# A change to a kernel

A Trainium2 kernel in Tile for eight cores. Each change is traced through the code before it is run; then its result is given, and at the end why.

## The inputs

From the reference program:

~~~python
D_MODEL = 1024
BATCH = 1
SEQ = 1024
DEPTH = 2
CHUNK = 64
N_AB = (DEPTH + 1) // 2
N_C = DEPTH // 2
RMS_EPS = 1e-6
RG_WIDTH = D_MODEL
RG_BLOCKS = 16
RG_BLOCK = RG_WIDTH // RG_BLOCKS
RG_CONV = 4
RG_C = 8.0
HG_HEADS = 8
HG_DK = D_MODEL // HG_HEADS
HG_DV = D_MODEL // HG_HEADS
HG_KW = HG_HEADS * HG_DK
HG_VW = HG_HEADS * HG_DV
AB_SPLITS = (RG_WIDTH, RG_WIDTH, HG_KW, HG_KW, HG_VW, HG_VW)
AB_IN = sum(AB_SPLITS)
AB_OUT = RG_WIDTH + HG_VW
RW_HEAD = 64
RW_HEADS = D_MODEL // RW_HEAD
RW_WIDTH = RW_HEADS * RW_HEAD
RW_DECAY_LORA = 64
RW_AAA_LORA = 64
RW_GN_EPS = 64e-5
kernel_name = "hybrid_rglru_hgrn2_rwkv7_trunk"
_first_inputs = setup_float32
_narrow_inputs = setup_float32
~~~

The reference program's inputs, by name, type and shape, before any split over the cores:

~~~text
x: bfloat16 [1, 1024, 1024]
pre_norm: bfloat16 [2, 1024]
post_norm: bfloat16 [2, 1024]
ab_w_in: bfloat16 [1, 1024, 6144]
ab_w_out: bfloat16 [1, 2048, 1024]
rg_conv_w: bfloat16 [1, 4, 1024]
rg_conv_b: bfloat16 [1, 1024]
rg_w_a: bfloat16 [1, 16, 64, 64]
rg_b_a: bfloat16 [1, 1024]
rg_w_x: bfloat16 [1, 16, 64, 64]
rg_b_x: bfloat16 [1, 1024]
rg_lambda: bfloat16 [1, 1024]
hg_lower_bounds: bfloat16 [3, 1024]
hg_out_norm: bfloat16 [1, 128]
rw_mu: bfloat16 [1, 6, 1024]
rw_w_in: bfloat16 [1, 4, 1024, 1024]
rw_w_out: bfloat16 [1, 1024, 1024]
rw_w0: bfloat16 [1, 1024]
rw_w1: bfloat16 [1, 1024, 64]
rw_w2: bfloat16 [1, 64, 1024]
rw_a0: bfloat16 [1, 1024]
rw_a1: bfloat16 [1, 1024, 64]
rw_a2: bfloat16 [1, 64, 1024]
rw_k_k: bfloat16 [1, 1024]
rw_k_a: bfloat16 [1, 1024]
rw_r_k: bfloat16 [1, 16, 64]
rw_ln_w: bfloat16 [1, 1024]
rw_ln_b: bfloat16 [1, 1024]
~~~

## The kernel

This version passes the check below. Parts that the changes do not touch are left out, as marked.

~~~python
import math
from contextlib import ExitStack
import numpy as np
import concourse.bass as bass
from concourse import mybir
from concourse.libnrt import PhysicalAddress, get_dma_mask_from_physical, logical_to_physical_core_id
CORES = ("core_a", "core_b", "hbm")
BF = mybir.dt.bfloat16
F32 = mybir.dt.float32
AF = mybir.ActivationFunctionType
OP = mybir.AluOpType
AX = mybir.AxisListType
RG = [list(range(8))]
LN_HALF = math.log(0.5)
DECAY = math.exp(-0.5)
def input_shard_spec():
    ch = CORES
    return {
        "x": (None, ch, None),
        "rg_conv_w": (None, None, ch), "rg_conv_b": (None, ch), "rg_b_a": (None, ch),
        "rg_b_x": (None, ch), "rg_lambda": (None, ch), "hg_lower_bounds": (None, ch),
        "rw_w0": (None, ch), "rw_a0": (None, ch), "rw_k_k": (None, ch), "rw_k_a": (None, ch),
        "rw_ln_w": (None, ch), "rw_ln_b": (None, ch), "rg_w_a": (None, ch, None, None),
        "rg_w_x": (None, ch, None, None), "rw_r_k": (None, ch, None),
        "rw_w2": (None, None, ch), "rw_a2": (None, None, ch),
    }
# ... lines 27 to 44 left out
DBG = None
def phys_of(arm, logical):
    return PhysicalAddress.from_phys(logical_to_physical_core_id(logical, arm.node_id_4, trn_type="TRN2"), node_id=arm.node_id_4)
def send_mask(arm, src, dst):
    return get_dma_mask_from_physical(*(logical_to_physical_core_id(c, arm.node_id_4, trn_type="TRN2") for c in (src, dst)))
def kernel(tc, ins, outs):
# ... lines 51 to 62 left out
    with st:
        P = st.enter_context(tc.sbuf_pool(name="persist", bufs=1))
        st.enter_context(stp)
        st.enter_context(stb)
        st.enter_context(st1)
        st.enter_context(st2)
        PS = stp.enter_context(tc.psum_pool(name="ps", bufs=1))
        WB = stb.enter_context(tc.sbuf_pool(name="weights", bufs=1))
        W = st1.enter_context(tc.sbuf_pool(name="work1", bufs=1, side="right"))
        cnt = [0]
        def T(pool, shape, dt, tag, bufs=1):
            cnt[0] += 1
            return pool.tile(shape, dt, name=f"{tag}_{cnt[0]}", tag=tag, bufs=bufs)
        def PJ():
            return T(PS, [128, 2, 512], F32, "pj", 2)
        def MM(dt=F32):
            return T(PS, [128, 512 if dt == F32 else 1024], dt, "mm", 4)
        def FT(n=1024):
            return T(W, [128, n], F32, "F", 5)
        def BT(n=1024):
            return T(W, [128, n], BF, "B", 9)
        def flat(ps):
            return ps[:].rearrange("p h f -> p (h f)")
        def v3(t, j=128):
            return t[:].rearrange("p (c j) -> p c j", j=j)
        def fl(t):
            return t[:].rearrange("p a b -> p (a b)")
        def dump(ap):
            t = T(P, [128, 1024], BF, "dump", 1)
            ve.tensor_copy(out=t[:], in_=ap)
            sy.dma_start(out=outs[0][0, 128 * ndump[0]:128 * ndump[0] + 128, :], in_=t[:])
            ndump[0] += 1
        EX = {n: T(P, [128, 8, 128], BF, "ex_" + n) for n in ("hr", "orr", "hid", "k", "r", "v", "g", "y")}
        EX["halo"] = T(P, [8, 1024], BF, "ex_halo")
        xT = T(WB, [128, 4, 8, 2, 128], BF, "big0")
        stc = ExitStack()
        st.enter_context(stc)
        cc = stc.enter_context(tc.collective(replica_groups=RG, shared_outs=[t[:] for t in EX.values()] + [xT[:]], sems=len(EX) + 4))
        sem_of = dict(zip(EX, cc.sems))
        def exchange(nm, src, **pat):
            dst = EX[nm]
            n = cc.remote_dma_broadcast_einops(dst[:], src, remote_sem=sem_of[nm], **pat)
            cc.wait_inc(sem_of[nm], n, acquire=[dst[:]])
            return dst
        def gather_x(j, src):
            sem = cc.sems[len(EX) + j]
            n = cc.remote_dma_broadcast_einops(xT[:, j], src, remote_sem=sem, repeat="R p k f -> S p R k f")
            cc.wait_inc(sem, n, acquire=[xT[:, j]])
        def a2a(nm, src):
            return exchange(nm, src[:], rearrange="R p S f -> S p R f")
        sync_dep = mybir.DependencyInfo(mybir.DependencyClass.Sync, mybir.DependencyReason.DATA)
        nosync_dep = mybir.DependencyInfo(mybir.DependencyClass.NoSync, mybir.DependencyReason.DATA)
        paced = []
        def paced_load(dst, src, n):
            k = 8 // n
            for q in range(n):
                d = sy.dma_start(out=dst[:, k * q:k * q + k, :], in_=src[:, k * q:k * q + k, :])
                if len(paced) > 1:
                    tc.add_manual_dep(d.ins, paced[-2].ins.name, sync_dep, reason="bounded prefetch")
                paced.append(d)
        x0 = T(P, [128, 1024], BF, "x0")
        sy.dma_start(out=x0[:], in_=ins["x"][0])
        C = T(P, [128, C_END], BF, "C")
# ... lines 126 to 129 left out
        def load_w(s):
            src = ins["ab_w_in"][0][:, bass.ds(pid * 128 + 1024 * s, 128)].rearrange("(k p) n -> p k n", p=128)
            return sy.dma_start(out=wi[:, :, s, :], in_=src)
# ... lines 133 to 139 left out
        def small(c0, n, src, t=spb):
            sy.dma_start(out=t[:, c0:c0 + n], in_=src)
# ... lines 142 to 185 left out
        def load_wr(m, tag):
            wr[m] = T(WB, [128, 8, 1024], BF, tag)
            paced_load(wr[m], ins["rw_w_in"][0, m].rearrange("(k p) d -> p k d", p=128), 4)
# ... lines 189 to 192 left out
        def col(c):
            return sp[:, c:c + 1]
# ... lines 195 to 200 left out
        def D1(c):
            return sc[:, c:c + 1]
# ... lines 203 to 210 left out
        man = ExitStack()
        st.enter_context(man)
        man.enter_context(tc.manual_schedule(engines={mybir.EngineType.Activation}))
        def lnexp():
            ac.preload_act_table_set("natural_log_exp_and_others")
        def silutanh():
            ac.preload_act_table_set("silu_and_others")
# ... lines 218 to 235 left out
        tc.add_manual_dep(late.ins, last.ins.name, sync_dep, reason="x first")
# ... lines 237 to 266 left out
        def proj_part(ps, sec, ks):
            for k in ks:
                for h in range(2):
                    pe.matmul(ps[:, h, :], lhsT=wi[:, k, sec, :], rhs=xT[:, k // 2, 4 * h:4 * h + 4, k % 2, :], start=(k == 0), stop=(k == 7))
        manpe = ExitStack()
        st.enter_context(manpe)
        manpe.enter_context(tc.manual_schedule(engines={mybir.EngineType.PE}))
        ps_f, ps_q = PJ(), PJ()
        proj_part(ps_f, 3, range(0, 2))
# ... lines 276 to 282 left out
        H = [slice(0, 512), slice(512, 1024)]
# ... lines 284 to 301 left out
        def split_exp(Gv, n, j):
            d = FT()
            dv = d[:].rearrange("p (c e j) -> p c e j", e=2, j=j)
            ref = Gv[:, :, 0, j - 1:j].to_broadcast([128, n, j])
            po.tensor_tensor(out=dv[:, :, 0, :], in0=ref, in1=Gv[:, :, 0, :], op=OP.subtract)
            po.tensor_tensor(out=dv[:, :, 1, :], in0=Gv[:, :, 1, :], in1=ref, op=OP.subtract)
            e = BT()
            ac.activation(out=e[:], in_=d[:], func=AF.Exp)
            return e
        def kq(e, j):
            o = BT()
            ov, ev = (t[:].rearrange("p (c e j) -> p c e j", e=2, j=j) for t in (o, e))
            kv, qv = (t[:].rearrange("p (c e j) -> p c e j", e=2, j=j) for t in (k1, qs))
            ve.tensor_tensor(out=ov[:, :, 0, :], in0=ev[:, :, 0, :], in1=kv[:, :, 0, :], op=OP.mult)
            ve.tensor_tensor(out=ov[:, :, 1, :], in0=ev[:, :, 1, :], in1=qv[:, :, 1, :], op=OP.mult)
            return o
# ... lines 318 to 339 left out
        KT = T(W, [128, 8, 128], BF, "KT")
# ... lines 341 to 362 left out
        V = T(W, [128, 8, 128], BF, "V")
# ... lines 364 to 390 left out
        U = T(W, [128, 8, 128], BF, "U")
        for g in range(2):
# ... lines 393 to 397 left out
            for t in ts:
                if t == 0:
                    ve.tensor_copy(out=U[:, 0, :], in_=zs[t])
                else:
                    lastu = ve.scalar_tensor_tensor(out=U[:, t, :], in0=U[:, t - 1, :], scalar=aend[:, t:t + 1], in1=zs[t], op0=OP.mult, op1=OP.add)
        hgm = C[:, C_HG:C_HG + 128].unsqueeze(1).to_broadcast([128, 4, 128])
# ... lines 404 to 417 left out
        tc.add_manual_dep(hsc.ins, lastu.ins.name, nosync_dep, reason="state chain first")
# ... lines 419 to 423 left out
        H = [slice(0, 512), slice(512, 1024)]
# ... lines 425 to 451 left out
        X = st2.enter_context(tc.sbuf_pool(name="work2", bufs=1, reuse_waits="tile", side="right"))
# ... lines 453 to 463 left out
        def F2(n=1024):
            return T(X, [128, n], F32, "F2", 1)
        def B2(n=1024):
            return T(X, [128, n], BF, "B2", 16)
# ... lines 468 to 476 left out
        for h in range(2):
            for k in range(8):
                pe.matmul(pm[h][:], lhsT=hr[:, k, :], rhs=wo[0][:, k, 512 * h:512 * h + 512], start=(k == 0), stop=False)
        for h in range(2):
            for k in range(8):
                pe.matmul(pm[h][:], lhsT=orr[:, k, :], rhs=wo[1][:, k, 512 * h:512 * h + 512], start=False, stop=(k == 7))
        wro = T(P, [128, 8, 1024], BF, "big2")
        paced_load(wro, ins["rw_w_out"][0].rearrange("(k p) d -> p k d", p=128), 4)
        H = [slice(0, 512), slice(512, 1024)]
        def rms2(srcs, c0):
            for h in range(2):
                jk = B2()
                ac.activation(out=jk[:, H[h]], in_=srcs[h], func=AF.Square, accum_out=D1(c0 + h))
            ve.tensor_tensor(out=D1(c0 + 2), in0=D1(c0), in1=D1(c0 + 1), op=OP.add)
            ac.activation(out=D1(c0 + 2), in_=D1(c0 + 2), func=AF.Ln, scale=1.0 / 1024, bias=D1(eps6))
            ac.activation(out=D1(c0 + 2), in_=D1(c0 + 2), func=AF.Exp, scale=-0.5)
            return D1(c0 + 2)
        pmw = F2()
        for h in range(2):
            ve.tensor_tensor(out=pmw[:, H[h]], in0=pm[h][:], in1=rows[:, 0, H[h]], op=OP.mult)
        r1 = rms2([pm[0][:], pm[1][:]], 32)
        x1 = T(P, [128, 1024], F32, "x1")
        x1w = B2()
        u1 = T(X, [128, 1024], BF, "u1")
        for h in range(2):
            ve.scalar_tensor_tensor(out=x1[:, H[h]], in0=pmw[:, H[h]], scalar=r1, in1=x0[:, H[h]], op0=OP.mult, op1=OP.add)
        ve.tensor_tensor(out=x1w[:, H[0]], in0=x1[:, H[0]], in1=rows[:, 1, H[0]], op=OP.mult)
        r2 = rms2([x1[:, H[0]], x1[:, H[1]]], 36)
        po.tensor_tensor(out=x1w[:, H[1]], in0=x1[:, H[1]], in1=rows[:, 1, H[1]], op=OP.mult)
        ve.tensor_scalar(out=u1[:], in0=x1w[:], scalar1=r2, scalar2=None, op0=OP.mult)
        hrow = exchange("halo", u1[127:128, :], repeat="R p f -> S (R p) f")
        pd, pu = [MM(), MM()], [MM(), MM()]
        dmat = C[:, C_D:C_D + 128]
        uT, dT = T(X, [128, 1024], BF, "uT"), T(X, [128, 1024], BF, "dT")
        for rhs, pp, dst, eng in ((dmat, pd, dT, ve), (ident, pu, uT, ac)):
            for h in range(2):
                for k in range(4):
                    pe.matmul(pp[h][:, 128 * k:128 * k + 128], lhsT=u1[:, 512 * h + 128 * k:512 * h + 128 * k + 128], rhs=rhs, start=(k == 0), stop=(k == 3))
                if eng is ac:
                    ac.activation(out=dst[:, H[h]], in_=pp[h][:], func=AF.Copy)
                else:
                    ve.tensor_copy(out=dst[:, H[h]], in_=pp[h][:])
        def mix(m, eng):
            t = B2()
            eng.tensor_tensor(out=t[:], in0=dT[:], in1=mu[:, m].rearrange("p a b -> p (a b)"), op=OP.mult)
            eng.tensor_tensor(out=t[:], in0=t[:], in1=uT[:], op=OP.add)
            c0 = v3(t)[:, :, 0]
            eng.tensor_tensor(out=c0, in0=c0, in1=fix[:, m, :], op=OP.add)
            return t
        silutanh()
        ph = MM()
        for k in range(8):
            pe.matmul(ph[:, 0:128], lhsT=wl[:, k, :], rhs=uT[:, 128 * k:128 * k + 128], start=(k == 0), stop=False)
        for k in range(8):
            pe.matmul(ph[:, 0:128], lhsT=wlm[:, k, :], rhs=dT[:, 128 * k:128 * k + 128], start=False, stop=False)
        phal = MM()
        for k in range(8):
            pe.matmul(phal[:, k:k + 1], lhsT=hrow[:, 128 * k:128 * k + 128], rhs=hal[:], start=True, stop=True)
        hcol = T(X, [128, 8], BF, "hcol")
        fix = T(X, [128, 4, 8], F32, "fix")
        ve.tensor_copy(out=hcol[:], in_=phal[:, 0:8])
        ve.tensor_tensor(out=fix[:], in0=muc[:, 0:4, :], in1=phal[:, 0:8].unsqueeze(1).to_broadcast([128, 4, 8]), op=OP.mult)
        for k in range(8):
            pe.matmul(ph[:, 0:1], lhsT=wlm[:, k, :], rhs=hcol[:, k:k + 1], start=False, stop=(k == 7))
        hid = T(X, [128, 128], BF, "hidt")
        ac.activation(out=hid[0:64, :], in_=ph[0:64, 0:128], func=AF.Tanh)
        ac.activation(out=hid[64:128, :], in_=ph[64:128, 0:128], func=AF.Copy)
        hf = fl(exchange("hid", hid[:], repeat="R p f -> S p R f"))
        mixes = {m: mix(m, ve) for m in (1, 3, 0, 2)}
        def send(nm, src):
            return cc.remote_dma_broadcast_einops(EX[nm][:], src[:], remote_sem=sem_of[nm], rearrange="R p S f -> S p R f")
        def recv(nm, n):
            cc.wait_inc(sem_of[nm], n, acquire=[EX[nm][:]])
            return EX[nm]
        def snd():
            return T(X, [128, 8, 128], BF, "snd", 2)
        def proj_piece(m, pp, s_):
            o = slice(128 * (s_ % 4), 128 * (s_ % 4) + 128)
            for k in range(8):
                pe.matmul(pp[s_ // 4][:, o], lhsT=wr[m][:, k, 128 * s_:128 * s_ + 128], rhs=mixes[m][:, 128 * k:128 * k + 128],
                          start=(k == 0 and s_ % 4 == 0), stop=(k == 7 and s_ % 4 == 3))
        def proj_half(m, pp, h):
            for k in range(8):
                pe.matmul(pp[:], lhsT=mixes[m][:, 128 * k:128 * k + 128], rhs=wr[m][:, k, 512 * h:512 * h + 512], start=(k == 0), stop=(k == 7))
        mandv = ExitStack()
        st.enter_context(mandv)
        mandv.enter_context(tc.manual_schedule(engines={mybir.EngineType.DVE}))
        pj = PJ()
        pk = [pj[:, 0, :], pj[:, 1, :]]
        sk = snd()
        for s_ in range(6):
            proj_piece(1, pk, s_)
        ac.activation(out=fl(sk)[:, H[0]], in_=pk[0], func=AF.Copy)
        thz = T(X, [128, 8, 129], F32, "thz")
        po.memset(thz[:, :, 0:1], 0.0)
        tha = B2()
        for h in range(2):
            pz = MM()
            pe.matmul(pz[:], lhsT=w2[0:64, :], rhs=hf[0:64, H[h]], start=True, stop=True)
            ac.activation(out=thz[:, 4 * h:4 * h + 4, 1:129], in_=pz[:].rearrange("p (c t) -> p c t", t=128), func=AF.Tanh, scale=0.5, bias=D1(14))
        pas = [MM(), MM()]
        for h in range(2):
            pe.matmul(pas[h][:], lhsT=w2[64:128, :], rhs=hf[64:128, H[h]], start=True, stop=True)
        for s_ in range(6, 8):
            proj_piece(1, pk, s_)
        ac.activation(out=fl(sk)[:, H[1]], in_=pk[1], func=AF.Copy)
        nk = send("k", sk)
        for h in range(2):
            ac.activation(out=tha[:, H[h]], in_=pas[h][:], func=AF.Tanh, scale=0.5, bias=D1(15))
        lnexp()
        Rc = T(X, [128, 8, 129], F32, "Rc")
        ac2 = T(X, [128, 2, 8], F32, "ac2")
        alr = T(X, [128, 8], F32, "alr")
        kp, hb, ksq, rn, kk = B2(), B2(), B2(), F2(), B2()
        def dscan(h):
            t4 = slice(4 * h, 4 * h + 4)
            ve.tensor_scalar(out=thz[:, t4, 1:129], in0=thz[:, t4, 1:129], scalar1=1.0, scalar2=None, op0=OP.add)
            ve.tensor_tensor_scan(out=fl(Rc)[:, 516 * h:516 * h + 516], data0=rm129[:, 516 * h:516 * h + 516],
                                  data1=fl(thz)[:, 516 * h:516 * h + 516], initial=0.0, op0=OP.mult, op1=OP.add)
        def dcentre(h):
            t4 = slice(4 * h, 4 * h + 4)
            ve.tensor_copy(out=ac2[:, 0, t4], in_=Rc[:, t4, 64])
            ve.tensor_tensor(out=Rc[:, t4], in0=Rc[:, t4], in1=ac2[:, 0, t4].unsqueeze(2).to_broadcast([128, 4, 129]), op=OP.subtract)
        dscan(0)
        dcentre(0)
        ve.tensor_scalar(out=kp[:], in0=tha[:], scalar1=D1(16), scalar2=D1(17), op0=OP.mult, op1=OP.add)
        dscan(1)
        ve.tensor_scalar(out=hb[:], in0=tha[:], scalar1=0.5, scalar2=0.5, op0=OP.mult, op1=OP.add)
        sg = snd()
        pg = [MM(), MM()]
        for h in range(2):
            proj_half(3, pg[h], h)
        rck = recv("k", nk)
        kr = fl(rck)
        for h in range(2):
            ve.tensor_tensor(out=ksq[:, H[h]], in0=kr[:, H[h]], in1=kr[:, H[h]], op=OP.mult)
            po.tensor_tensor(out=kp[:, H[h]], in0=kp[:, H[h]], in1=kr[:, H[h]], op=OP.mult)
        dcentre(1)
        pns = [MM(), MM()]
        for h in range(2):
            pe.matmul(pns[h][:], lhsT=blkk[:], rhs=ksq[:, H[h]], start=True, stop=True)
            ve.tensor_scalar(out=rn[:, H[h]], in0=pns[h][:], scalar1=1e-24, scalar2=None, op0=OP.max)
        EA, ER, EI = B2(), B2(), B2()
        def ei(h):
            t4 = slice(4 * h, 4 * h + 4)
            ac.activation(out=v3(EI)[:, t4], in_=Rc[:, t4, 1:129], func=AF.Exp, scale=0.5 * DECAY)
        def ea(h):
            t4 = slice(4 * h, 4 * h + 4)
            ac.activation(out=v3(EA)[:, t4], in_=Rc[:, t4, 0:128], func=AF.Exp, scale=-0.5 * DECAY)
        def rnorm(h):
            ac.activation(out=rn[:, H[h]], in_=rn[:, H[h]], func=AF.Ln, scale=1e9)
            ac.activation(out=rn[:, H[h]], in_=rn[:, H[h]], func=AF.Exp, scale=-0.5, bias=D1(lnhk))
        ac.activation(out=fl(sg)[:, H[0]], in_=pg[0][:], func=AF.Copy)
        ei(0)
        ea(0)
        ac.activation(out=fl(sg)[:, H[1]], in_=pg[1][:], func=AF.Copy)
        ng = send("g", sg)
        rnorm(0)
        rnorm(1)
        ei(1)
        ea(1)
        ac.activation(out=v3(ER), in_=Rc[:, :, 1:129], func=AF.Exp, scale=-0.5 * DECAY)
        SC = T(WB, [128, 8, 2, 4, 128], BF, "big0")
        BB = T(WB, [128, 8192], BF, "big1")
        AR = BB[:, 0:2048].rearrange("p (t a j) -> p t a j", t=8, a=2)
        Bt, Kt, BtT, KtT, vt = (BB[:, 2048 + 1024 * i:3072 + 1024 * i].rearrange("p (t j) -> p t j", t=8) for i in range(5))
        yg = BB[:, 7168:8192]
        for h in range(2):
            t4 = slice(4 * h, 4 * h + 4)
            po.tensor_tensor(out=Kt[:, t4], in0=v3(kp)[:, t4], in1=v3(EI)[:, t4], op=OP.mult)
        for h in range(2):
            t4 = slice(4 * h, 4 * h + 4)
            ve.tensor_tensor(out=hb[:, H[h]], in0=hb[:, H[h]], in1=EI[:, H[h]], op=OP.mult)
            ve.scalar_tensor_tensor(out=kk[:, H[h]], in0=kr[:, H[h]], scalar=col(S_KK), in1=rn[:, H[h]], op0=OP.mult, op1=OP.mult)
            ve.tensor_tensor(out=AR[:, t4, 0, :], in0=v3(kk)[:, t4], in1=v3(EA)[:, t4], op=OP.mult)
            ve.tensor_tensor(out=Bt[:, t4], in0=v3(hb)[:, t4], in1=v3(kk)[:, t4], op=OP.mult)
        mandv.close()
        ve.tensor_tensor(out=ac2[:, 1, 0:7], in0=Rc[:, 0:7, 128], in1=ac2[:, 0, 1:8], op=OP.add)
        ac.activation(out=alr[:, 0:7], in_=ac2[:, 1, 0:7], func=AF.Exp, scale=-0.5 * DECAY)
        manpe.close()
        man.close()
        stp.close()
        PS = st.enter_context(tc.psum_pool(name="ps2", bufs=1, reuse_waits="tile"))
        def M1(dt=F32):
            return T(PS, [128, 512 if dt == F32 else 1024], dt, "m", 6)
        def MW():
            return T(PS, [128, 512], F32, "w", 2)
        def g16(ap):
            return ap.rearrange("p (c j) -> p c j", j=64)
        load = [0.0, 0.0]
        def evac(dst, src, n=512):
            cd, ca = 0.06 + 0.00105 * n, 0.04 + 0.00086 * n
            i = 0 if load[0] + cd <= load[1] + ca else 1
            load[i] += (cd, ca)[i]
            if i == 0:
                ve.tensor_copy(out=dst, in_=src)
            else:
                ac.copy(out=dst, in_=src)
        manpe2 = ExitStack()
        st.enter_context(manpe2)
        pass
        m_first = [M1()]
        NN = T(WB, [128, 16, 2, 2, 128], BF, "big3")
        nfree = list(range(16))
        XX = T(X, [128, 4, 8, 128], BF, "mu")
        mA = C[:, C_MA:C_MA + 128].unsqueeze(1).unsqueeze(1).to_broadcast([128, 2, 2, 128])
        mR = C[:, C_MR:C_MR + 128].unsqueeze(1).unsqueeze(1).to_broadcast([128, 2, 2, 128])
        AtN = C[:, C_NEG:C_NEG + 128]
        got = {}
        def rproj(s_):
            if s_ == 0:
                got["pr"] = [MW(), MW()]
            proj_piece(0, got["pr"], s_)
        def rsend():
            sr = snd()
            for h in range(2):
                evac(fl(sr)[:, H[h]], got["pr"][h][:])
            got["nr"] = send("r", sr)
            recv("g", ng)
        def vproj(h):
            if h == 0:
                got["sv"] = snd()
            pp = MW()
            proj_half(2, pp, h)
            evac(fl(got["sv"])[:, H[h]], pp[:])
            if h == 1:
                got["nv"] = send("v", got["sv"])
                recv("r", got["nr"])
                for h in range(2):
                    t4 = slice(4 * h, 4 * h + 4)
                    ve.tensor_tensor(out=AR[:, t4, 1, :], in0=EX["r"][:, t4], in1=v3(ER)[:, t4], op=OP.mult)
                    load[0] += 0.34
        def vcentre():
            recv("v", got["nv"])
            vr = fl(EX["v"])
            vm = T(X, [128, 16], F32, "vm")
            ve.tensor_reduce(out=vm[:], in_=g16(vr), axis=AX.X, op=OP.add)
            ve.tensor_scalar(out=vm[:], in0=vm[:], scalar1=1.0 / 64, scalar2=None, op0=OP.mult)
            ve.tensor_tensor(out=g16(BB[:, 6144:7168]), in0=g16(vr), in1=vm[:].unsqueeze(2).to_broadcast([128, 16, 64]), op=OP.subtract)
            load[0] += 2.5
        def transposed(src, dst):
            p_ = M1(BF)
            for t in range(8):
                pe.transpose(p_[:, 128 * t:128 * t + 128], src[:, t, :], ident)
            evac(dst, p_[:].rearrange("p (t j) -> p t j", t=8), 1024)
        def scores(g, b):
            ps_ = [m_first.pop() if m_first else M1(), M1()]
            for a_ in range(2):
                t = 2 * g + a_
                for lhs, o in ((Bt, 0), (Kt, 128)):
                    for h in range(2):
                        hp = slice(64 * h, 64 * h + 64)
                        pe.matmul(ps_[h][:, 256 * a_ + o:256 * a_ + o + 128], lhsT=lhs[hp, t, :], rhs=AR[hp, t, b, :], start=True, stop=True)
            for h in range(2):
                pv = ps_[h][:].rearrange("p (t a j) -> p t a j", t=2, a=2)
                so = SC[:, 2 * g:2 * g + 2, h].rearrange("p t (a b) j -> p t a b j", b=2)[:, :, :, b, :]
                if b == 0:
                    ve.tensor_tensor(out=so, in0=pv, in1=mA, op=OP.mult)
                    load[0] += 0.6
                else:
                    evac(so, pv)
                    po.tensor_tensor(out=so, in0=so, in1=mR, op=OP.mult)
        def scoresA(g):
            scores(g, 0)
        def scoresR(g):
            scores(g, 1)
        def quad(ap):
            return ap.rearrange("p (q j) -> p q j", j=128)
        def xt(g):
            px = M1(BF)
            for a_ in range(2):
                for h in range(2):
                    o = 256 * a_ + 128 * h
                    pe.transpose(px[:, o:o + 128], SC[:, 2 * g + a_, h, 0, :], ident)
            evac(XX[:, g, 0:4, :], quad(px[:, 0:512]))
        FF = []
        WW = []
        def rhs0(g):
            if not WW:
                WW.append(T(WB, [128, 8192], BF, "big5"))
            p_ = M1()
            for a_ in range(2):
                t = 2 * g + a_
                pe.matmul(p_[:, 256 * a_:256 * a_ + 128], lhsT=AR[:, t, 0, :], rhs=AtN, start=True, stop=True)
                for h in range(2):
                    pe.matmul(p_[:, 256 * a_ + 128 + 64 * h:256 * a_ + 192 + 64 * h], lhsT=SC[:, t, h, 2, :], rhs=vt[:, t, 64 * h:64 * h + 64],
                              start=True, stop=True)
            evac(WW[0][:, 512 * g:512 * g + 512], p_[:])
        Nc = {(g, 0): [[SC[:, 2 * g + a_, h, 0, :] for h in range(2)] for a_ in range(2)] for g in range(4)}
        nslot = {}
        def power(g, lev):
            last = lev == 5
            nr = 64 if last else 128
            c0 = 128 - nr
            sl = nslot[g, lev + 1] = nfree.pop(0)
            pn_ = M1()
            for a_ in range(2):
                for h in range(2):
                    o = 256 * a_ + 128 * h
                    pe.matmul(pn_[0:nr, o + c0:o + 128], lhsT=XX[:, g, 2 * a_ + h, 0:nr], rhs=Nc[g, lev][a_][h][:, c0:128], start=True, stop=True)
            if lev < 5:
                px = M1()
                xc = 64 if lev == 4 else 128
                for a_ in range(2):
                    for h in range(2):
                        o = 256 * a_ + 128 * h
                        pe.matmul(px[:, o:o + xc], lhsT=Nc[g, lev][a_][h], rhs=XX[:, g, 2 * a_ + h, 0:xc], start=True, stop=True)
            nd = NN[:, sl].rearrange("p a b c -> p (a b) c")
            evac(nd[0:nr, :, c0:128], quad(pn_[:])[0:nr, :, c0:128], 4 * nr)
            if lev < 5:
                evac(XX[:, g, 0:4, 0:xc], quad(px[:])[:, :, 0:xc], 4 * xc)
            Nc[g, lev + 1] = [[NN[:, sl, a_, h, :] for h in range(2)] for a_ in range(2)]
        def apply(g, lev):
            last = lev == 6
            W4 = WW[0][:, 512 * g:512 * g + 512].rearrange("p (a b h k) -> p a b h k", a=2, b=2, h=2)
            pw = M1()
            pwv = pw[:].rearrange("p (a b h k) -> p a b h k", a=2, b=2, h=2)
            on_act = not last and load[0] + 0.62 > load[1] + 0.52
            for a_ in range(2):
                for h in range(2):
                    if last:
                        pe.matmul(pwv[64:128, a_, :, h, :], lhsT=Nc[g, 6][a_][h][0:64, 64:128], rhs=W4[0:64, a_, :, h, :], start=True, stop=True,
                                  tile_position=(0, 64))
                    else:
                        pe.matmul(pwv[:, a_, :, h, :], lhsT=Nc[g, lev][a_][h], rhs=W4[:, a_, :, h, :], start=True, stop=not on_act)
                        if on_act:
                            pe.matmul(pwv[:, a_, :, h, :], lhsT=ident, rhs=W4[:, a_, :, h, :], start=False, stop=True)
            lo = 64 if last else 0
            wv = WW[0][lo:128, 512 * g:512 * g + 512]
            if on_act:
                ac.copy(out=wv, in_=pw[lo:128, :])
                load[1] += 0.48
            else:
                ve.tensor_tensor(out=wv, in0=pw[lo:128, :], in1=wv, op=OP.add)
                load[0] += 0.6
            if lev > 0:
                nfree.append(nslot[g, lev])
        blk = C[:, C_BLK:C_BLK + 128]
        gst = T(X, [128, 16], F32, "gst")
        py = {}
        G = {}
        def setup():
            F4 = T(WB, [128, 4096], F32, "big4")
            G["Ps"] = F4[:, 0:1024].rearrange("p (t j) -> p t j", t=8)
            G["Wg"], G["Bg"] = F4[:, 1024:2048], F4[:, 2048:3072]
            G["q"] = [F4[:, 3072 + 256 * i:3328 + 256 * i] for i in range(4)]
            G["Ph"], G["RT"], G["St"], G["ysn"] = (WW[0][:, 2048 + 1024 * i:3072 + 1024 * i].rearrange("p (t j) -> p t j", t=8) for i in range(4))
            po.memset(G["St"][:, 0, :], 0.0)
        def wpart(t, b, h=None):
            w = WW[0][:, 512 * (t // 2) + 256 * (t % 2) + 128 * b:512 * (t // 2) + 256 * (t % 2) + 128 * b + 128]
            return w if h is None else w[:, 64 * h:64 * h + 64]
        def maps(t):
            if t < 7:
                p_ = M1()
                pe.matmul(p_[:, 0:128], lhsT=wpart(t, 0), rhs=BtT[:, t, :], start=True, stop=False)
                pe.matmul(p_[:, 0:128], lhsT=ident, rhs=ident, start=False, stop=True)
                pe.matmul(p_[:, 128:256], lhsT=BtT[:, t, :], rhs=wpart(t, 1), start=True, stop=False)
                pe.matmul(p_[:, 128:256], lhsT=KtT[:, t, :], rhs=vt[:, t, :], start=False, stop=True)
                ve.tensor_tensor(out=G["Ph"][:, t, :], in0=p_[:, 0:128], in1=blk, op=OP.mult)
                ve.scalar_tensor_tensor(out=G["Ps"][:, t, :], in0=p_[:, 128:256], scalar=alr[:, t:t + 1], in1=blk, op0=OP.mult, op1=OP.mult)
                load[0] += 0.45
            pr = M1()
            pe.matmul(pr[:, 0:128], lhsT=ident, rhs=AR[:, t, 1, :], start=True, stop=False)
            for h in range(2):
                pe.matmul(pr[64 * h:64 * h + 64, 0:128], lhsT=wpart(t, 0, h), rhs=SC[:, t, h, 1, :], start=False, stop=True,
                          tile_position=(0, 64 * h))
            evac(G["RT"][:, t, :], pr[:, 0:128], 128)
        def readout_local(t):
            if t % 2 == 0:
                py[t // 2] = MW()
            for h in range(2):
                oh = py[t // 2][:, 128 * (t % 2) + 64 * h:128 * (t % 2) + 64 * h + 64]
                pe.matmul(oh, lhsT=SC[:, t, h, 1, :], rhs=wpart(t, 1, h), start=(t % 2 == 0 and h == 0), stop=False)
                pe.matmul(oh, lhsT=SC[:, t, h, 3, :], rhs=vt[:, t, 64 * h:64 * h + 64], start=False, stop=False)
        def chain(t):
            if t < 7:
                p2 = M1()
                pe.matmul(p2[:, 0:128], lhsT=G["Ph"][:, t, :], rhs=G["St"][:, t, :], start=True, stop=True)
                ve.scalar_tensor_tensor(out=G["St"][:, t + 1, :], in0=p2[:, 0:128], scalar=alr[:, t:t + 1], in1=G["Ps"][:, t, :], op0=OP.mult, op1=OP.add)
                load[0] += 0.25
        def readout_state(t):
            pe.matmul(py[t // 2][:, 128 * (t % 2):128 * (t % 2) + 128], lhsT=G["RT"][:, t, :], rhs=G["St"][:, t, :], start=False, stop=(t % 2 == 1))
        def gate_silu():
            gc, sig, ex = B2(), B2(), F2()
            ve.tensor_scalar(out=gc[:], in0=fl(EX["g"]), scalar1=-40.0, scalar2=None, op0=OP.max)
            ac.activation(out=ex[:], in_=gc[:], func=AF.Exp, scale=-1.0)
            ac.activation(out=ex[:], in_=ex[:], func=AF.Ln, bias=D1(one_c))
            ac.activation(out=sig[:], in_=ex[:], func=AF.Exp, scale=-1.0)
            po.tensor_tensor(out=sig[:], in0=sig[:], in1=gc[:], op=OP.mult)
            G["gate"] = sig
            load[0] += 0.34
            load[1] += 2.85
        def bonus():
            rkr = B2()
            po.tensor_tensor(out=rkr[:], in0=kp[:], in1=fl(EX["r"]), op=OP.mult)
            hsr = T(X, [128, 2], BF, "hsr")
            po.tensor_tensor(out=hsr[:], in0=C[:, C_HS:C_HS + 2], in1=col(S_RK).to_broadcast([128, 2]), op=OP.mult)
            G["rkr"], G["hsr"] = rkr, hsr
        def gate_terms():
            rkr, hsr = G["rkr"], G["hsr"]
            pb = M1()
            for t in range(8):
                pe.matmul(pb[:, 2 * t:2 * t + 2], lhsT=rkr[:, 128 * t:128 * t + 128], rhs=hsr[:], start=True, stop=True)
            bon = T(X, [128, 16], F32, "bon")
            ve.tensor_copy(out=bon[:], in_=pb[:, 0:16])
            Wg, Bg, gr = G["Wg"], G["Bg"], G["gate"]
            po.tensor_tensor(out=quad(Wg), in0=v3(gr), in1=lnrows[:, 0, :].unsqueeze(1).to_broadcast([128, 8, 128]), op=OP.mult)
            po.tensor_tensor(out=g16(Bg), in0=g16(fl(EX["v"])), in1=bon[:].unsqueeze(2).to_broadcast([128, 16, 64]), op=OP.mult)
            po.tensor_tensor(out=quad(Bg), in0=quad(Bg), in1=lnrows[:, 1, :].unsqueeze(1).to_broadcast([128, 8, 128]), op=OP.add)
            po.tensor_tensor(out=Bg, in0=Bg, in1=gr[:], op=OP.mult)
        def norm(g):
            s4, cs = slice(4 * g, 4 * g + 4), slice(256 * g, 256 * g + 256)
            ysq, yw = G["q"][g % 2], G["q"][2 + g % 2]
            ac.activation(out=ysq, in_=py[g][:, 0:256], func=AF.Square)
            ve.tensor_tensor(out=yw, in0=py[g][:, 0:256], in1=G["Wg"][:, cs], op=OP.mult)
            ve.tensor_reduce(out=gst[:, s4], in_=g16(ysq), axis=AX.X, op=OP.add)
            ac.activation(out=gst[:, s4], in_=gst[:, s4], func=AF.Ln, scale=1.0 / 64, bias=D1(gneps))
            ac.activation(out=gst[:, s4], in_=gst[:, s4], func=AF.Exp, scale=-0.5)
            ve.tensor_tensor(out=g16(yw), in0=g16(yw), in1=gst[:, s4].unsqueeze(2).to_broadcast([128, 4, 64]), op=OP.mult)
            ve.tensor_tensor(out=yg[:, cs], in0=yw, in1=G["Bg"][:, cs], op=OP.add)
            load[0] += 1.4
            load[1] += 0.7
        def send_prep(g):
            pt_ = M1(BF)
            for t_ in range(2):
                pe.transpose(pt_[:, 128 * t_:128 * t_ + 128], yg[:, 256 * g + 128 * t_:256 * g + 128 * t_ + 128], ident)
            ac.activation(out=G["ysn"][:, 2 * g:2 * g + 2, :], in_=pt_[:, 0:256].rearrange("p (t j) -> p t j", t=2), func=AF.Copy)
        todo = [(-30 + s_, rproj, (s_,)) for s_ in range(8)]
        todo += [(-22, rsend, ()), (-12, scoresA, (0,)), (-11.5, scoresA, (1,)), (-11, vproj, (0,)), (-10.5, xt, (0,)), (-10.2, xt, (1,)),
                 (-10, vproj, (1,)), (-9.5, scoresA, (2,)), (-8.8, scoresA, (3,)), (-8.5, xt, (2,)), (-7.9, xt, (3,)),
                 (-0.5, gate_silu, ()), (-5.1, scoresR, (0,)), (-4.1, scoresR, (1,)), (-7.3, vcentre, ()), (-2.8, bonus, ()),
                 (-5.6, rhs0, (0,)), (-5.5, rhs0, (1,)), (-3.9, setup, ()), (-1.8, transposed, (Bt, BtT)), (-0.8, transposed, (Kt, KtT)),
                 (0.3, scoresR, (2,)), (1.2, scoresR, (3,)), (-3.3, rhs0, (2,)), (-3.2, rhs0, (3,)), (2.2, gate_terms, ())]
        for lev in range(6):
            todo += [(-9.2 + lev, power, (0, lev)), (-9 + lev, power, (1, lev))]
            todo += [(-5.3 + lev, power, (2, lev)), (-5.25 + lev, power, (3, lev))]
        for lev in range(7):
            todo += [(-5.0 + lev, apply, (0, lev)), (-4.95 + lev, apply, (1, lev)), (-2.6 + lev, apply, (2, lev)), (-2.5 + lev, apply, (3, lev))]
        for t in range(4):
            todo += [(2.2 + 0.2 * t, maps, (t,)), (2.3 + 0.2 * t, readout_local, (t,)), (3.2 + 0.5 * t, chain, (t,)), (3.6 + 0.5 * t, readout_state, (t,))]
        for t in range(4, 8):
            todo += [(4.6 + 0.2 * (t - 4), maps, (t,)), (4.65 + 0.2 * (t - 4), readout_local, (t,)), (5.2 + 0.5 * (t - 4), chain, (t,)), (5.6 + 0.5 * (t - 4), readout_state, (t,))]
        todo += [(4.61, norm, (0,)), (5.61, norm, (1,)), (5.7, send_prep, (0,)), (6.5, send_prep, (1,)), (6.3, norm, (2,)), (7.3, norm, (3,)),
                 (8.5, send_prep, (2,)), (9.5, send_prep, (3,))]
        for _, fn, arg in sorted(todo, key=lambda e: e[0]):
            fn(*arg)
        ysn = G["ysn"]
        vr = fl(EX["v"])
        manpe2.close()
        yrc = a2a("y", ysn)
        stc.close()
        wu2 = M1()
        for _ in range(8):
            pe.matmul(wu2[:], lhsT=ident, rhs=ysn[:, 4:8, :], start=True, stop=True)
        pf = [M1(), M1()]
        for h in range(2):
            for k in range(8):
                pe.matmul(pf[h][:], lhsT=yrc[:, k, :], rhs=wro[:, k, 512 * h:512 * h + 512], start=(k == 0), stop=(k == 7))
        pfw, ob = F2(), T(P, [128, 1024], BF, "ob")
        for h in range(2):
            ve.tensor_tensor(out=pfw[:, H[h]], in0=pf[h][:], in1=rows[:, 2, H[h]], op=OP.mult)
        r3 = rms2([pf[0][:], pf[1][:]], 40)
        Q = [slice(256 * q, 256 * q + 256) for q in range(4)]
        for q in range(4):
            ve.scalar_tensor_tensor(out=ob[:, Q[q]], in0=pfw[:, Q[q]], scalar=r3, in1=x1[:, Q[q]], op0=OP.mult, op1=OP.add)
        if DBG == 2:
            dump(x1[:])
            dump(yg)
            dump(ob[:])
            dump(kr)
            dump(kk[:])
            dump(kp[:])
            return
        allot = T(WB, [128, 4, 8, 256], BF, "big0")
        allo = [allot[:, q] for q in range(4)]
        with tc.collective(replica_groups=RG, shared_outs=[allot[:]], sems=4) as cg:
            for arm in tc.SwitchCoreId([mybir.EngineType.Pool]):
                root = arm.logical - arm.logical % 8
                if arm.logical == root:
                    cg.wait_entry_barrier(synchronizes=[allot[:]])
                    n = sum(send_mask(arm, root + r, root).bit_count() for r in range(1, 8))
                    for q in range(4):
                        cg.wait_inc(cg.sems[q], n, acquire=[allo[q]])
                else:
                    dst = phys_of(arm, root)
                    for q in range(4):
                        cg.remote_dma(allo[q][:, arm.logical % 8, :], ob[:, Q[q]], remote_sem=cg.sems[q], pid=dst.pnc, routing_id=dst.rid,
                                      dma_engine_mask=send_mask(arm, arm.logical, root))
        with tc.If(pid == 0):
            osrc = outs[0][0].rearrange("(r p) d -> p r d", p=128)
            sy.dma_start(out=osrc[:, 0, :], in_=ob[:])
            for q in range(4):
                (ac, sy)[q % 2].dma_start(out=osrc[:, 1:8, Q[q]], in_=allo[q][:, 1:8, :])
~~~

## The check

Each version is built for the chip and then run in the instruction-level simulator with its race detector on. The run must end, and the outputs must be finite and agree with the reference within bounds. A version can fail by a data race, a semaphore race, a deadlock, NaN or inf, wrong values, a read of memory that it has not written, or a refusal by the build. The simulator fills memory that was never written with NaN and refuses most reads of bytes that still belong to an earlier tile. Tile gives a tile its slot at its first write; tiles of one tag take their slots in the order in which the code first writes them, while other ready work may be reordered; a deadlock over slots is found when the kernel is built. The race detector takes semaphore waits and drains, with what follows from them, as order. Queue order serves between TensorE's matmuls and transposes, except in the row-tile case below; on another engine it does not order a compute instruction's write after an earlier compute instruction's read, whatever the distance. It also counts as data races, when nothing orders them, two engines on one PSUM bank and 32-partition quadrant, reads included; two matmuls from different row tiles of one tiling mode into one bank and quadrant; and two Pool instructions in which different Q7 cores both read or both write the same 16 partitions, the cores being counted from each operand's start partition. A wait on an engine's compute instruction covers its earlier compute instructions. Most reads of SBUF or PSUM bytes last written under another tensor's name are refused, padding included.

## Change 1, to the kernel above

~~~diff
--- before.py
+++ after.py
@@ -674,7 +674,7 @@
                 ac.copy(out=dst, in_=src)
         manpe2 = ExitStack()
         st.enter_context(manpe2)
-        pass
+        manpe2.enter_context(tc.manual_schedule(engines={mybir.EngineType.PE, mybir.EngineType.DVE, mybir.EngineType.Activation}))
         m_first = [M1()]
         NN = T(WB, [128, 16, 2, 2, 128], BF, "big3")
         nfree = list(range(16))
@@ -915,7 +915,7 @@
         for t in range(4):
             todo += [(2.2 + 0.2 * t, maps, (t,)), (2.3 + 0.2 * t, readout_local, (t,)), (3.2 + 0.5 * t, chain, (t,)), (3.6 + 0.5 * t, readout_state, (t,))]
         for t in range(4, 8):
-            todo += [(4.6 + 0.2 * (t - 4), maps, (t,)), (4.65 + 0.2 * (t - 4), readout_local, (t,)), (5.2 + 0.5 * (t - 4), chain, (t,)), (5.6 + 0.5 * (t - 4), readout_state, (t,))]
+            todo += [(4.6 + 0.2 * (t - 4), maps, (t,)), (4.9 + 0.02 * (t - 4) + (0.92 if t > 5 else 0), readout_local, (t,)), (5.2 + 0.5 * (t - 4), chain, (t,)), (5.6 + 0.5 * (t - 4), readout_state, (t,))]
         todo += [(4.61, norm, (0,)), (5.61, norm, (1,)), (5.7, send_prep, (0,)), (6.5, send_prep, (1,)), (6.3, norm, (2,)), (7.3, norm, (3,)),
                  (8.5, send_prep, (2,)), (9.5, send_prep, (3,))]
         for _, fn, arg in sorted(todo, key=lambda e: e[0]):
~~~

### Trace

1. Hunks in order.
   - `pass` becomes `manpe2.enter_context(tc.manual_schedule(engines={PE, DVE, Activation}))`. From there to `manpe2.close()` these queues keep code order. Touched, among others: tags `m` (6 slots), `w` (2), `B2`, `F2`, `snd`, `big0`, `big1`, `big3` to `big5`, `mu`.
   - `readout_local` for t = 4..7 gets key `4.9 + 0.02 * (t - 4) + (0.92 if t > 5 else 0)`. Touched: first writes of `py[2]`, `py[3]` (tag `w`) and their accumulation order.

2. Keys by hand. Old `readout_local`: 4.65, 4.85, 5.05, 5.25. New: 4.90, 4.92, 5.86, 5.88. Nearby: `norm(0)` 4.61, `norm(1)` 5.61; `readout_state` 5.6, 6.1, 6.6, 7.1 for t = 4..7; `norm(2)` 6.3, `norm(3)` 7.3; `maps` 4.6, 4.8, 5.0, 5.2.

3. Hunk 1, tag `w`. With fixed order, a tile is safe when it takes a slot whose earlier tile finishes earlier in code. `rproj` takes two tiles, at -30 and -26, freed by `rsend` at -22. `vproj(0)` takes one at -11 and evacuates it within the call; `vproj(1)` likewise at -10. `py[0]` is first written at 2.3 and `py[1]` at 2.7, so both slots are held. Does `py[2]` at 4.90 find a slot? `norm(0)` at 4.61 holds the last reads of `py[0]`, so yes. `py[3]` at 5.86 follows `norm(1)` at 5.61, the last reads of `py[1]`. With the old key 5.05, PE would have stood before `py[3]` while `readout_state(3)` at 5.1, which `norm(1)` needs, waited behind it. The second hunk removes that cycle.

4. Tag `m`, six slots. `scores` uses two tiles, `power` two, `maps` two (`p_`, `pr`); `apply`, `chain`, `xt`, `transposed`, `rhs0`, `gate_terms`, `send_prep` one each. Each is read out in its own call, so at most two are live in code order. `m_first` is merely named early; its slot comes at the first write, in `scoresA(0)` at -12.

5. Are the accumulations intact after the move? `py[2]`: t = 4 h = 0 at 4.90 has `start=True`; t = 5 at 4.92 adds at other columns; `readout_state(4)` at 5.6 and `(5)` at 6.1 add, the latter with stop; `norm(2)` reads at 6.3. `py[3]`: start at 5.86, t = 7 at 5.88, states at 6.6 and 7.1, read at 7.3. The Trainium skill's PSUM page says `first_mm` clears the whole bank's bits on the written quadrants, later matmuls overwriting clear columns and adding to set ones. One start per bank, issued first, is therefore sound.

6. Operands of the moved calls. `SC[:, t, h, 1, :]` for t = 4, 5 comes from `scoresR(2)` at 0.3 and t = 6, 7 from `scoresR(3)` at 1.2; `wpart(t, 1, h)` is final after `apply(2, 6)` at 3.4 and `apply(3, 6)` at 3.5; `vt` is written at -7.3. All precede 4.9. `readout_state(7)` needs `St[7]` from `chain(6)` at 6.2 and `RT[7]` from `maps(7)` at 5.2.

7. Do the other slots allow code order? `F2` has one slot: `rn` is dead before the region, `ex` lives inside `gate_silu`, and `pfw` follows. `B2`: `rkr` at -2.8, `gc` and `sig` at -0.5, three new tiles against 16 slots after the mixes and exponentials are spent. `big3` (`NN`) is first written at -9.2, after the last `wr` read at -10; `big5` at -5.6 is later still. Which tag holds which `wr` is left out, yet every `wr` read ends before both. `XX` on `mu` begins at -10.5, after the mixes.

8. `snd`, two slots: `sr` follows `sk`, `sv` follows `sg`, each waiting on a send traced earlier. Could waits across cores lock now that DVE is in order? `rsend` sends r then receives g; `vproj(1)` sends v then receives r; `vcentre` receives v. Every core runs this sequence, and each value awaited was sent earlier in code. Pool is outside the set, and its placing among these waits is the scheduler's; the code lets every wait follow its send.

9. Does fixed order open a race? `norm` reads `py[g]` on ACT and then DVE, one bank; Tile serialises that by semaphore, whatever order it is given. `scores` sends row tiles 0 and 64 to separate tiles `ps_[0]` and `ps_[1]`. The `manual_schedule` contexts for PE, DVE and ACT are closed before this one opens.

10. Weighing. No slot, accumulation or data edge points backward in code order. The riskiest new access is the first write of `py[3]` at 5.86 under two `w` slots; `norm(1)` at 5.61 closes it. The remainder of doubt is Pool's order around the receives. A pass is forecast; a deadlock would be the likeliest failure.

Verdict before the run: it passes the check (chance of passing: 85 in 100).

### Result

The version passed the check.

## Why change 1 passed

A near version deadlocked:

~~~text
concourse.bass_interp.DeadlockException: Deadlock detected!
Tile w_306_1944 (needed by I-1945, InstMatmult from kernel.py::849) is waiting for a slot of tag 'w' of pool 'ps2' (bufs=2); all of that tag's slots are held by w_290_1844, w_300_1908.
If the tiles on a line above must be live at the same time, raise bufs= for their tag or give some of them another tag.
Core 0, ins I-1946, InstMatmult from kernel.py::850 deadlocked waiting for instruction I-1945, InstMatmult from kernel.py::849 to start in instruction I-1946
Core 0, ins I-1947, InstMatmult from kernel.py::849 deadlocked waiting for instruction I-1946, InstMatmult from kernel.py::850 to start in instruction I-1947
[cut]
~~~

From that version to this one:

~~~diff
--- before.py
+++ after.py
@@ -916,5 +916,5 @@
             todo += [(2.2 + 0.2 * t, maps, (t,)), (2.3 + 0.2 * t, readout_local, (t,)), (3.2 + 0.5 * t, chain, (t,)), (3.6 + 0.5 * t, readout_state, (t,))]
         for t in range(4, 8):
-            todo += [(4.6 + 0.2 * (t - 4), maps, (t,)), (4.65 + 0.2 * (t - 4), readout_local, (t,)), (5.2 + 0.5 * (t - 4), chain, (t,)), (5.6 + 0.5 * (t - 4), readout_state, (t,))]
+            todo += [(4.6 + 0.2 * (t - 4), maps, (t,)), (4.9 + 0.02 * (t - 4) + (0.92 if t > 5 else 0), readout_local, (t,)), (5.2 + 0.5 * (t - 4), chain, (t,)), (5.6 + 0.5 * (t - 4), readout_state, (t,))]
         todo += [(4.61, norm, (0,)), (5.61, norm, (1,)), (5.7, send_prep, (0,)), (6.5, send_prep, (1,)), (6.3, norm, (2,)), (7.3, norm, (3,)),
                  (8.5, send_prep, (2,)), (9.5, send_prep, (3,))]
~~~

The place most open to breaking is the first write of `py[3]` on tag `w`, which has two slots. `manual_schedule` now holds PE, DVE and Activation to code order, so a tile's first write must not wait for a slot whose release needs work that stands behind that write on one of these queues.

The near version fixed the same queues but kept `4.65 + 0.2 * (t - 4)`, so `readout_local(6)` ran at 5.05. `py[1]` is then still held: `readout_state(3)` at 5.1 writes it and `norm(1)` at 5.61 reads it, both later in code. Counting the `T` calls, `py[1]`, `py[2]` and `py[3]` are ten and six apart, which matches `w_290`, `w_300` and the waiting `w_306`. I-1945 therefore stood at the head of PE, with the matmul of `readout_state(3)` behind it, which `norm(1)` needs before its reads can free `py[1]`.

The new key puts `readout_local(6)` at 5.86, after `norm(1)`; `py[2]` at 4.90 follows `norm(0)` at 4.61. The release of each slot now stands in code before the write that needs it.

The rule, that a queue in code order cannot wait for a slot whose release lies behind it, follows from the code and the message. The unfixed kernel could keep 5.05 because ready work might be reordered.

On a chip. No chip run of this version is shown, and a pass in the simulator leaves that open.

The trace in hindsight. The forecast was right. Step 3 decided it: it named the cycle of 5.05, 5.1 and 5.61 that the near version met, and the order 5.61 before 5.86 that removes it. Step 8's doubt about receives across cores is settled for this run; since `cc.wait_inc` executes nothing by default, its calls hold no queue. Its remark on where Pool work is placed rests on the scheduler, not on printed lines. Step 7 leans on left-out lines for the tags of `wr`, and says so.

To carry over. When a change holds several engines to code order, list for each pool tag every tile's first write, and check that the last accesses, reads or writes, of the tile whose slot it needs come earlier in that order, together with the work those accesses depend on.
